# A change to a kernel

A Trainium2 kernel in Tile. Each change is traced through the code before it is run; then its result is given, and at the end why.

## The inputs

From the reference program:

~~~python
D_MODEL = 1024
BATCH = 1
SEQ = 512
DEPTH = 2
GRID_W = 64
CTX_LEN = 256
N_MIXERS = 2
N_LAYERS_A = (DEPTH + N_MIXERS - 1) // N_MIXERS
N_LAYERS_B = DEPTH // N_MIXERS
N_MOD = 6
NORM_EPS = 1e-6
CHUNK = 128
GMLP_WIDTH = 2 * D_MODEL
GMLP_GROUP_CH = 128
GMLP_GROUPS = GMLP_WIDTH // GMLP_GROUP_CH
LN_EPS = 1e-5
RWKV_HEAD = 64
RWKV_HEADS = D_MODEL // RWKV_HEAD
DECAY_LORA = 64
AAA_LORA = 64
GATE_LORA = 160
GN_EPS = 64e-5
N_DIR = 2
N_GROUPS = 4
EXPERTS_PER_GROUP = 8
N_EXPERTS = N_GROUPS * EXPERTS_PER_GROUP
EXPERT_HIDDEN = 512
TOP_K = 2
MOE_BLOCK = 128
HEAD_DIM = 64
BLOCK = 128
A_HEADS = 8
A_KV_HEADS = 2
A_WINDOW = 128
B_HEADS = 8
B_CONFIGS = ((128, 1), (512, 4), (2048, 16))
NUM_BUCKETS = 32
MAX_DISTANCE = 2048
C_HEADS = 16
C_Q_RANK = 256
C_KV_RANK = 128
C_NOPE = 64
C_ROPE = 32
C_V = 64
ROPE_THETA = 10000.0
EPS = 1e-6
A_WIDTH = A_HEADS * HEAD_DIM
A_KV_WIDTH = A_KV_HEADS * HEAD_DIM
B_WIDTH = B_HEADS * HEAD_DIM
AB_WIDTH = A_WIDTH + B_WIDTH
def setup_inputs(seed=0):
    out = dict(first_inputs(seed))
    for name, value in second_inputs(seed + 1).items():
        if name != "x":
            out[name + "_2"] = value
    return out
def setup_inputs(seed=0):
    import zlib
    import numpy as np
    out = dict(_drawn_inputs(seed))
    spreads = {}
    factors = {'ga_b_in': 4.689,
     'ga_ln_g': 3.171,
     'ga_ln_b': 8.0,
     'ga_b_out': 4.057,
     'rw_w1': 6.46,
     'rw_w2': 7.443,
     'rw_a1': 2.755,
     'rw_k_k': 2.849,
     'rw_ln_g': 2.81,
     'rw_ln_b': 8.0,
     'moe_b_grp': 4.407,
     'moe_b_exp': 7.235,
     'norm_w_2': 8.0,
     'ab_sinks_2': 8.0,
     'c_q_norm_2': 8.0,
     'c_kv_norm_2': 8.0,
     'final_norm_2': 2.817}
    for name, (base, spread) in spreads.items():
        noise = np.random.default_rng([zlib.crc32(name.encode()), seed]).standard_normal(out[name].shape)
        drawn = base * np.exp(spread * noise) if base else spread * noise
        out[name] = jnp.asarray(drawn.astype(out[name].dtype))
    for name, factor in factors.items():
        out[name] = (out[name] * factor).astype(out[name].dtype)
    return out
~~~

## The kernel

This version passes the check below. Parts that the changes do not touch are left out, as marked.

~~~python
import math
from contextlib import ExitStack
import numpy as np
import concourse.bass as bass
import concourse.tile as tile
from concourse import mybir
from concourse.masks import make_identity
F32 = mybir.dt.float32
F32R = mybir.dt.float32r
BF = mybir.dt.bfloat16
I32 = mybir.dt.int32
U32 = mybir.dt.uint32
# ... lines 13 to 18 left out
KD = D // P
# ... lines 20 to 32 left out
    K = Ctx()
    nc = tc.nc
    K.tc, K.nc, K.A, K.out, K.es = tc, nc, A, out, es
    c = es.enter_context(tc.tile_pool(name="const", bufs=1))
    K.const = c
    K.ident = c.tile([P, P], F32, name="ident")
    make_identity(nc, K.ident)
    K.nhalf = c.tile([P, 8], F32, name="nhalf")
    nc.vector.memset(K.nhalf, -0.5)
    K.dram = es.enter_context(tc.tile_pool(name="dram", bufs=1, space=DRAM))
    K.nw = 0
    K.was = ExitStack()
# ... lines 45 to 47 left out
def open_wa(K, name, n=4, raw=3, side="left"):
    K.wn = n, raw
    K.wa = K.was.enter_context(K.tc.tile_pool(name=name, bufs=1, side=side))
def half(K, src, h, n=2048, tag="wh"):
# ... lines 52 to 54 left out
def split(nc, x, hi, lo):
    nc.scalar.copy(hi, x)
# ... lines 57 to 59 left out
    def __init__(self, K, src, n=4096, pool=None):
# ... lines 61 to 81 left out
    K.x = pool.tile([P, nt, D], F32, name="xall")
# ... lines 83 to 94 left out
        self.K, self.l, self.p = K, l, p
# ... lines 96 to 108 left out
        K, l, s = self.K, self.l, self.s
# ... lines 110 to 150 left out
def bc_row(K, pool, src, n, tag, bufs=None, name=None):
# ... lines 152 to 154 left out
def mod_row(K, pool, rows, z, vec, tag, bufs=None):
    r = rows[z:z + 1, vec, :]
    return bc_row(K, pool, bass.AP(tensor=r.tensor, offset=r.offset, ap=[[0, P], [1, D]]), D, tag, bufs)
def mod_rows(K, pool, rows, vec, tag, bufs=None):
    r = rows[0:1, vec, :]
    return bc_row(K, pool, bass.AP(tensor=r.tensor, offset=r.offset, ap=[[0, P], [4 * D, 2], [1, D]]), 2 * D, tag, bufs)
def rms_T(K, pool, pp, x, t, rs, dst, tt, scale_shift, ntok=P):
# ... lines 162 to 186 left out
def rms_T2(K, pool, pp, x, rs, dst, tt, scale_shift, xn=None):
# ... lines 188 to 205 left out
def gmlp(K, ada, step, xpool):
    nc, tc, A = K.nc, K.tc, K.A
    col, rows = ada.col, ada.rows
    with tc.tile_pool(name="gm", bufs=1) as s, tc.tile_pool(name="gmt", bufs=2) as s2, \
            tc.tile_pool(name="gmp", bufs=4, space=PSUM) as p, tc.tile_pool(name="gmq", bufs=3, space=PSUM) as q:
# ... lines 211 to 215 left out
        with tc.tile_pool(name="gmh", bufs=1) as sh, ExitStack() as eu:
# ... lines 217 to 219 left out
            with tc.tile_pool(name="gmx", bufs=2) as sx:
# ... lines 221 to 283 left out
        with tc.tile_pool(name="gmo", bufs=2) as so:
            r1 = rows[0:1, GT1, :]
            for nb in range(2):
# ... lines 287 to 291 left out
                for t in range(NT):
                    vh = so.tile([P, 2, 2048], F32R, name="vh")
                    nc.scalar.copy(vh[:, 0, :], v[:, t, :])
# ... lines 295 to 302 left out
def modulated(K, xpool):
    with K.tc.tile_pool(name="ada", bufs=1) as s, K.tc.tile_pool(name="adap", bufs=1, space=PSUM) as p:
# ... lines 305 to 315 left out
def moe(K, l, nt, rows):
# ... lines 317 to 322 left out
    with tc.tile_pool(name="mo", bufs=1, side="right") as s:
# ... lines 324 to 332 left out
        with tc.tile_pool(name="mox", bufs=2) as s2, tc.tile_pool(name="mow", bufs=1) as wb, \
                tc.tile_pool(name="mop", bufs=2, space=PSUM) as p:
# ... lines 335 to 363 left out
        with tc.tile_pool(name="moc", bufs=3, side="right") as s2:
# ... lines 365 to 378 left out
def overflow(K, s, l, nt, hrow, ybuf, ov):
# ... lines 380 to 386 left out
    with tc.If(some > 0):
        with tc.tile_pool(name="ovt", bufs=2) as s2, tc.tile_pool(name="ovp", bufs=1, space=PSUM) as p:
# ... lines 389 to 394 left out
        with tc.For_i(0, NE, 1) as e:
            with tc.tile_pool(name="ovn", bufs=1) as s1:
# ... lines 397 to 399 left out
                with tc.For_i(0, n, 1) as j:
                    with tc.tile_pool(name="ovx", bufs=1) as s2, tc.tile_pool(name="ovq", bufs=2, space=PSUM) as p:
# ... lines 402 to 427 left out
            R = r2.tile([P, P], F16, name="R")
# ... lines 429 to 433 left out
def split_psum(nc, pool, ps, dst):
    nc.scalar.copy(dst[0], ps)
# ... lines 436 to 465 left out
def expert_out(K, s2, p, hT, w):
    nc = K.nc
    yo = s2.tile([P, D], F32, name="yo")
    for h in range(2):
# ... lines 470 to 472 left out
        (nc.vector.tensor_copy if h else nc.scalar.copy)(yo[:, h * 512:(h + 1) * 512], pd)
# ... lines 474 to 479 left out
def route(K, s, l, nt, rows, hrow, idx, wgt):
# ... lines 481 to 484 left out
    with tc.tile_pool(name="ro", bufs=1) as r1, tc.tile_pool(name="rt", bufs=2) as r2, \
            tc.tile_pool(name="rp", bufs=2, space=PSUM) as p:
# ... lines 487 to 509 left out
        for t in range(nt + 1):
# ... lines 511 to 519 left out
            if t > 0:
                u = t - 1
                h2T = r2.tile([P, KD, P], F32, name="h2T")
                for h in range(2):
# ... lines 524 to 526 left out
                        nc.tensor.transpose(pt[:, j, :], h2[u][:, k * P:(k + 1) * P], K.ident)
                    (nc.vector.tensor_copy if h else nc.scalar.copy)(h2T[:, 4 * h:4 * h + 4, :], pt)
                pl = p.tile([P, 36], F32, name="pl")
                for k in range(KD):
                    nc.tensor.matmul(pl, lhsT=h2T[:, k, :], rhs=wr[:, k, :], start=(k == 0), stop=(k == KD - 1))
                nc.vector.tensor_tensor(out=lg[:, u, :], in0=pl, in1=br, op=OP.add)
        nc.vector.tensor_copy(gl[:, :, 0:4], lg[:, :, 0:4])
        gm = r1.tile([P, nt, 8], F32, name="gm")
        gi = r1.tile([P, nt, 8], U32, name="gi")
        grp = r1.tile([P, nt, 1], F32, name="grp")
        for t in range(nt):
            nc.vector.max(gm[:, t, :], gl[:, t, :])
            nc.vector.max_index(gi[:, t, :], gm[:, t, :], gl[:, t, :])
        nc.vector.tensor_copy(grp, gi[:, :, 0:1])
        eg = r1.tile([P, nt, 4], F32, name="eg")
        nc.vector.tensor_tensor(out=eg, in0=lg[:, :, 0:4], in1=gm[:, :, 0:1].to_broadcast([P, nt, 4]), op=OP.subtract)
        nc.scalar.activation(eg, eg, AF.Exp)
        pg = r1.tile([P, nt, 1], F32, name="pgrp")
        nc.vector.tensor_reduce(out=pg, in_=eg, axis=mybir.AxisListType.X, op=OP.add)
        oh = r1.tile([P, nt, 4], F32, name="oh")
        nc.vector.tensor_tensor(out=oh, in0=i32_[:, None, 0:4].to_broadcast([P, nt, 4]),
                                in1=grp.to_broadcast([P, nt, 4]), op=OP.is_equal)
        el = r1.tile([P, nt, 4, EPG], F32, name="el")
        for t in range(nt):
            nc.vector.tensor_tensor(out=el[:, t], in0=lg[:, t, 4:36].rearrange("p (g j) -> p g j", j=EPG),
                                    in1=oh[:, t, :, None].to_broadcast([P, 4, EPG]), op=OP.mult)
        es = r1.tile([P, nt, EPG], F32, name="es")
        nc.vector.tensor_reduce(out=es, in_=el.rearrange("p t g j -> p t j g"), axis=mybir.AxisListType.X, op=OP.add)
        em = r1.tile([P, nt, 8], F32, name="em")
        ei = r1.tile([P, nt, 8], U32, name="ei")
        for t in range(nt):
            nc.vector.max(em[:, t, :], es[:, t, :])
            nc.vector.max_index(ei[:, t, :], em[:, t, :], es[:, t, :])
        d10 = r1.tile([P, nt, 1], F32, name="d10")
        nc.vector.tensor_tensor(out=d10, in0=em[:, :, 1:2], in1=em[:, :, 0:1], op=OP.subtract)
        nc.scalar.activation(d10, d10, AF.Exp)
        den = r1.tile([P, nt, 1], F32, name="den")
        nc.vector.scalar_tensor_tensor(den, d10, 1.0, pg, op0=OP.add, op1=OP.mult)
        nc.vector.reciprocal(wgt[:, :, 0:1], den)
        nc.vector.tensor_tensor(out=wgt[:, :, 1:2], in0=wgt[:, :, 0:1], in1=d10, op=OP.mult)
        ek = r1.tile([P, nt, 2], F32, name="ek")
        nc.vector.tensor_copy(ek, ei[:, :, 0:2])
        nc.vector.scalar_tensor_tensor(ek, grp.to_broadcast([P, nt, 2]), float(EPG), ek, op0=OP.mult, op1=OP.add)
        E = r1.tile([P, 2, nt, NE], F32, name="E")
        for k in range(2):
            nc.vector.tensor_tensor(out=E[:, k], in0=i32_[:, None, :].to_broadcast([P, nt, NE]),
                                    in1=ek[:, :, k:k + 1].to_broadcast([P, nt, NE]), op=OP.is_equal)
        Es = r1.tile([P, nt, NE], F16, name="Es")
        nc.vector.tensor_tensor(out=Es, in0=E[:, 0], in1=E[:, 1], op=OP.add)
        pr = p.tile([P, NT, NE], F32, name="pr", bufs=1)
        for t in range(nt):
            for u in range(t):
                nc.tensor.matmul(pr[:, t, :], lhsT=ones, rhs=Es[:, u, :], start=(u == 0), stop=False)
            nc.tensor.matmul(pr[:, t, :], lhsT=tri, rhs=Es[:, t, :], start=(t == 0), stop=True)
        rk = s.tile([P, 2, nt, 1], F32, name="rk")
        for k in range(2):
            tmp = r2.tile([P, nt, NE], F32, name="rtmp")
            nc.vector.tensor_tensor(out=tmp, in0=E[:, k], in1=pr[:, :nt, :], op=OP.mult)
            nc.vector.tensor_reduce(out=rk[:, k], in_=tmp, axis=mybir.AxisListType.X, op=OP.add)
        EC = s.tile([P, 2, nt, 2, NE], F16, name="EC")
        extra = s.tile([1, NE + 1], I32, name="extra")
        for k in range(2):
            for c in range(2):
                nc.vector.tensor_tensor(out=EC[:, k, :, c, :], in0=E[:, k],
                                        in1=tokid[:, c * k, :, None].to_broadcast([P, nt, NE]), op=OP.mult)
        slots(K, r2, p, nt, rk, EC, i128, idx.rearrange("p (c e) -> p c e", c=2))
        pc = p.tile([1, NE], F32, name="pc", bufs=1)
        for t in range(nt):
            nc.tensor.matmul(pc, lhsT=ones[:, 0:1], rhs=Es[:, t, :], start=(t == 0), stop=(t == nt - 1))
        cn = r1.tile([1, NE], F32, name="cn")
        nc.vector.tensor_copy(cn, pc)
        ex = r1.tile([1, NE + 1], F32, name="ex")
        nc.vector.tensor_scalar(ex[:, :NE], cn, float(P), None, op0=OP.is_gt)
        for j in range(2, nt):
            nc.vector.scalar_tensor_tensor(ex[:, :NE], cn, float(P * j), ex[:, :NE], op0=OP.is_gt, op1=OP.add)
        nc.vector.tensor_reduce(out=ex[:, NE:], in_=ex[:, :NE], axis=mybir.AxisListType.X, op=OP.max)
        nc.vector.tensor_scalar(ex[:, NE:], ex[:, NE:], 1.0, None, op0=OP.min)
        nc.vector.tensor_copy(extra, ex)
    return rk, EC, i128, extra
C = 64
# ... lines 607 to 612 stand in the diff
MU, KKC, KAC, RKC, W0C, A0C = 0, 6, 7, 8, 9, 11
def rwkv_project(K, col, per, right, pp, xpool, kD, kkD, vD):
    nc, tc, A = K.nc, K.tc, K.A
    T = NT * P
    TL = NL * P
    lx = per.tile([P, 2, 2, T], F32R, name="lxT")
    sg = per.tile([P, 2, TL], F32, name="sgT")
    cols = K.rcols
    with tc.tile_pool(name="r1", bufs=1) as sh, ExitStack() as es:
        hT = sh.tile([P, KD, T], F32, name="hT")
        with tc.tile_pool(name="rq", bufs=2, space=PSUM) as q, tc.tile_pool(name="r0", bufs=2) as s2:
            for t in range(NT):
                z = 0 if t < NL else 1
                ss = s2.tile([P, 1], F32, name="ss")
                sumsq(K, s2, K.x[:, t, :], ss)
                rs = rstd_of(K, s2, ss, 1, 1e-6, 1.0 / D)
                rms_T(K, s2, q, K.x, t, rs, hT, t, lambda k: (col[:, z, k, 0:1], col[:, z, k, 1:2]))
        xpool.close()
        xsp = right.enter_context(tc.tile_pool(name="xs", bufs=XS, side="right"))
        open_wa(K, "wa1", 2, 2, "right")
        s = es.enter_context(tc.tile_pool(name="r5", bufs=1))
        def shifted(k):
            h = hT[:, k, :]
            xx = s.tile([P, T], F32, name="xx", bufs=2)
            hl = h[:, :TL].rearrange("p (r w) -> p r w", w=64)
            xl = xx[:, :TL].rearrange("p (r w) -> p r w", w=64)
            if k < 2:
                nc.vector.tensor_tensor(out=xl[:, :, 1:], in0=hl[:, :, :-1], in1=hl[:, :, 1:], op=OP.subtract)
                nc.vector.tensor_scalar(xl[:, :, 0], hl[:, :, 0], -1.0, None, op0=OP.mult)
            elif k < 4:
                nc.vector.tensor_tensor(out=xl[:, :, :-1], in0=hl[:, :, 1:], in1=hl[:, :, :-1], op=OP.subtract)
                nc.vector.tensor_scalar(xl[:, :, 63], hl[:, :, 63], -1.0, None, op0=OP.mult)
            elif k < 6:
                nc.vector.tensor_tensor(out=xl[:, 1:, :], in0=hl[:, :-1, :], in1=hl[:, 1:, :], op=OP.subtract)
                nc.vector.tensor_scalar(xl[:, 0, :], hl[:, 0, :], -1.0, None, op0=OP.mult)
            else:
                nc.vector.tensor_tensor(out=xl[:, :-1, :], in0=hl[:, 1:, :], in1=hl[:, :-1, :], op=OP.subtract)
                nc.vector.tensor_scalar(xl[:, 7, :], hl[:, 7, :], -1.0, None, op0=OP.mult)
            if k < 4:
                nc.vector.tensor_tensor(out=xx[:, TL + 1:], in0=h[:, TL:T - 1], in1=h[:, TL + 1:], op=OP.subtract)
                nc.vector.tensor_scalar(xx[:, TL:TL + 1], h[:, TL:TL + 1], -1.0, None, op0=OP.mult)
            else:
                nc.vector.tensor_tensor(out=xx[:, TL:T - 1], in0=h[:, TL + 1:], in1=h[:, TL:T - 1], op=OP.subtract)
                nc.vector.tensor_scalar(xx[:, T - 1:], h[:, T - 1:], -1.0, None, op0=OP.mult)
            return xx
        def mix(xx, k, j, n):
            o = s.tile([P, T], F32, name="mx", bufs=4)
            nc.vector.scalar_tensor_tensor(o[:, :n], xx[:, :n], cols[:, MU + j, k:k + 1], hT[:, k, :n], op0=OP.mult, op1=OP.add)
            return o
        def halves(k, j, n):
            o = mix(shifted(k), k, j, n)
            t_ = xsp.tile([P, 2, T], F32R, name="xs")
            nc.scalar.copy(t_[:, 0, :n], o[:, :n])
            nc.vector.tensor_tensor(out=t_[:, 1, :n], in0=o[:, :n], in1=t_[:, 0, :n].bitcast(F32), op=OP.subtract)
            return t_
        def ahead(k, j, n, nxt):
            if k + XS - KD < KD:
                nxt.append(halves(k + XS - KD, j, n))
        s4 = es.enter_context(tc.tile_pool(name="r4", bufs=4))
        p = K.rp = pp.enter_context(tc.tile_pool(name="rp", bufs=6, space=PSUM))
        zero = s4.tile([P, 512], BF, name="zero", bufs=1)
        nc.vector.memset(zero, 0.0)
        bones = s4.tile([P, P], F32, name="bones", bufs=1)
        nc.vector.memset(bones, 0.0)
        for h in range(2):
            nc.vector.memset(bones[h * C:(h + 1) * C, h * C:(h + 1) * C], 1.0)
        tiny = s4.tile([P, 1], F32, name="tiny", bufs=1)
        nc.vector.memset(tiny, 1e-12)
        kh = s4.tile([P, KD], F32, name="kh", bufs=1)
        nc.vector.tensor_scalar(kh, cols[:, KKC, :], 0.5, None, op0=OP.mult)
        xv, xk, xr = [], [], []
        for c4 in range(2):
            w = W2(K, A["rw_wk"][c4])
            if c4:
                xv += [halves(k, 3, T) for k in range(XS - KD)]
            ps = [p.tile([P, 512], F32, name="ps", tag="mm") for j in range(4)]
            pr = [p.tile([P, 512], F32, name="ps", tag="mm") for j in range(2)]
            for x in pr:
                nc.tensor.matmul(x, lhsT=zero[:, :P], rhs=zero, start=True, stop=False, skip_group_check=True)
            for k in range(KD):
# ... lines 693 to 701 left out
            for j in range(4):
                c = 4 * c4 + j
                o = s4.tile([P, T], F32, name="ko")
                nc.scalar.copy(o[:, :512], ps[j])
# ... lines 706 to 717 left out
        for nb in range(2):
# ... lines 719 to 727 left out
            for t in range(NT):
                vo = s4.tile([P, T], F32, name="vo", tag="ko")[:, :512]
                (nc.vector.tensor_copy if t % 2 else nc.scalar.copy)(vo, ps[t])
                nc.scalar.dma_start(vD[t * P:(t + 1) * P, nb * 512:(nb + 1) * 512], vo)
        with tc.tile_pool(name="r3", bufs=1) as s3:
# ... lines 733 to 759 left out
            for i, x in enumerate((lw, la)):
                hi = s3.tile([P, T], F32R, name=f"lhi{i}", tag="g1" if i else "lhi")
                nc.vector.tensor_copy(hi, x)
                nc.scalar.copy(lx[:C, i, 0, :], hi[:C].bitcast(F32))
                nc.vector.tensor_copy(lx[:C, i, 1, :], hi[C:].bitcast(F32))
                nc.vector.tensor_tensor(out=x, in0=x, in1=hi.bitcast(F32), op=OP.subtract)
                nc.scalar.copy(lx[C:, i, 0, :], x[:C])
# ... lines 767 to 774 left out
def rwkv_r(K, xr, rD):
    nc, tc, A = K.nc, K.tc, K.A
    so = K.was.enter_context(tc.tile_pool(name="ro", bufs=2, side="right"))
    for c4 in range(2):
# ... lines 779 to 783 left out
        for j in range(4):
            o = so.tile([P, NL * P], F32, name="ro")
            (nc.vector.tensor_copy if j % 2 else nc.scalar.copy)(o, ps[j])
            nc.scalar.dma_start(rD[4 * c4 + j], o)
def two(a, b):
    return bass.AP(tensor=a.tensor, offset=a.offset, ap=[list(a.ap[0]), [b.offset - a.offset, 2], *[list(d) for d in a.ap[1:]]])
def rwkv_scan(K, lx, sg, xr, right, pp, rD, kD, kkD, vD, ygD):
    nc, tc, A = K.nc, K.tc, K.A
    T = NT * P
    TL = NL * P
    with tc.tile_pool(name="sc0", bufs=1) as s0, tc.tile_pool(name="sc1", bufs=1) as s1, ExitStack() as es:
        R = Ctx()
        R.s1, R.s4, R.q, R.tq, R.nq = s1, s1, K.rp, ("pn", "pn"), 2
        R.rows, R.er = ROWS0, nc.vector
        R.tags = dict(MT="ta", XR="tw", sol="tw", Vs="kT")
        R.lx, R.sg, R.rD, R.kD, R.kkD, R.vD, R.ygD = lx, sg, rD, kD, kkD, vD, ygD
        ii = s0.tile([P, C], F32, name="ii")
        nc.gpsimd.iota(ii, pattern=[[1, C]], base=0, channel_multiplier=0, allow_small_or_imprecise_dtypes=True)
        pc = s0.tile([P, 1], F32, name="pc")
        for h in range(2):
            nc.gpsimd.iota(pc[h * C:(h + 1) * C], pattern=[[0, 1]], base=0, channel_multiplier=1,
                           allow_small_or_imprecise_dtypes=True)
        R.id2 = s0.tile([P, C], F32, name="id2")
        nc.vector.tensor_scalar(R.id2, ii, pc, None, op0=OP.is_equal)
        pr = s0.tile([P, 1], F32, name="pr")
        nc.vector.tensor_scalar(pr, pc, -1.0, C - 1.0, op0=OP.mult, op1=OP.add)
        R.mR = s0.tile([P, 2, C], F32, name="mR")
        R.mL = s0.tile([P, 2, C], F32, name="mL")
        nc.vector.tensor_scalar(R.mL[:, 0], ii, pc, None, op0=OP.is_lt)
        nc.vector.tensor_scalar(R.mL[:, 1], ii, pr, None, op0=OP.is_gt)
        nc.vector.tensor_scalar(R.mR[:, 0], ii, pc, None, op0=OP.is_ge)
        nc.vector.tensor_scalar(R.mR[:C, 1], ii[:C], pr[:C], None, op0=OP.is_le)
        nc.vector.tensor_scalar(R.mR[C:, 1], ii[C:], pc[C:], None, op0=OP.is_le)
        R.mT = s0.tile([P, C], F32, name="mT")
        nc.vector.memset(R.mT, 0.0)
        for b in range(4):
            q = slice(32 * b, 32 * b + 32)
            nc.vector.tensor_scalar(R.mT[q, :32], ii[q, 32 * (b % 2):32 * (b % 2) + 32], pc[q], None, op0=OP.is_gt)
            if b % 2 == 0:
                nc.vector.memset(R.mT[q, 32:], 1.0)
        R.smask = s0.tile([P, T], BF, name="smask")
        nc.vector.memset(R.smask, 1.0)
        nc.vector.memset(R.smask.rearrange("p (c t) -> p c t", t=C)[:, :, 0], 0.0)
        R.hsel = head_sel(K, s0, "hsel")
        R.half = s0.tile([P, 6, KD], F32, name="half_c")
        cols = K.rcols
        nc.vector.tensor_scalar(R.half[:, 0:4, :], cols[:, W0C:W0C + 4, :], 0.5, None, op0=OP.mult)
        nc.vector.tensor_scalar(R.half[:, 4, :], cols[:, KAC, :], 0.5, None, op0=OP.mult)
        nc.vector.tensor_scalar(R.half[:, 5, :], cols[:, KAC, :], -0.5, 1.0, op0=OP.mult, op1=OP.add)
        R.RI, R.BK, R.AD, R.XF, R.Zx = [], [], [], [], []
        def operands(s, i):
            t = s.tile([P, 1 + 2 * NCH * 2, C], F32, name=f"BK{i}")
            nc.gpsimd.tensor_copy(t[:, 0, :], R.id2)
            R.BK.append(t)
            t = s.tile([P, 2, NCH, 2, C], F32, name=f"AD{i}")
            nc.gpsimd.memset(t, 0.0)
            R.AD.append(t)
            t = s.tile([P, 2, NCH, P], F32, name=f"XF{i}")
            nc.gpsimd.memset(t, 0.0)
            R.XF.append(t)
        def results(s, i):
            t = s.tile([P, 1 + 16, 2, C], F32, name=f"RI{i}")
            nc.gpsimd.memset(t, 0.0)
            for h in range(2):
                nc.gpsimd.tensor_copy(t[h * C:(h + 1) * C, 0, h, :], R.id2[h * C:(h + 1) * C])
            R.RI.append(t)
            t = s.tile([P, 2, 2, P], F32, name=f"Zx{i}")
            nc.vector.memset(t[C:, :, :, :C], 0.0)
            nc.vector.tensor_copy(t[C:, :, :, C:].rearrange("p a b c -> p (a b) c"), R.id2[C:, None, :].to_broadcast([C, 4, C]))
            R.Zx.append(t)
        operands(s0, 0)
        S = scan_decay(K, R, 0)
        solve(K, R, 0, S)
        rwkv_r(K, xr, rD)
        K.was.close()
        right.close()
        pp.close()
        s0 = es.enter_context(tc.tile_pool(name="sc4", bufs=1))
        R.s4, R.tags = s0, dict(MT="MT", XR="XR", sol="sol", Vs="sol")
        R.s2 = es.enter_context(tc.tile_pool(name="sc2", bufs=2))
        R.s3 = es.enter_context(tc.tile_pool(name="sc3", bufs=2))
        R.q = es.enter_context(tc.tile_pool(name="scq", bufs=1, space=PSUM))
        R.tq, R.nq = ("pp", "pq"), 1
        R.p = es.enter_context(tc.tile_pool(name="scp", bufs=1, space=PSUM))
# ... lines 868 to 883 stand in the diff
    T = NT * P
    def ch(ap_):
        return ap_.rearrange("p (c t) -> p c t", t=C)
    kT = s1.tile([P, T], F32, name="kT")
    nc.scalar.dma_start(kT, R.kD[c])
    w2 = s1.tile([P, 2, 2, P], F32, name="w2c")
    wh = s1.tile([P, 2, 2, P], F32R, name="w2h")
    wl = s1.tile([P, 2, 2, P], F32R, name="w2l")
    for i, nm in enumerate(("rw_w2", "rw_a2")):
        for h in range(2):
            nc.scalar.dma_start(w2[h * C:(h + 1) * C, i], ap(A[nm], c * P, [[D, C], [C * D, 2], [1, P]]))
    split(nc, w2, wh, wl)
# ... lines 896 to 902 stand in the diff
    S.km = km = s1.tile([P, 2, T], F32, name="km")
    L = s1.tile([P, 2, T], F32, name="L")
    S.Wt = Wt = s1.tile([P, 2, T], F32, name="Wt")
    ta = s1.tile([P, 2, T], F32, name="ta")
    for z in range(2):
        tw = s1.tile([P, T], F32, name="tw")
        for i, t_ in enumerate((tw, ta[:, z])):
            for (a, n) in ((0, 512), (512, 256)):
                ps = p.tile([P, 512], F32, name="pp", tag=R.tq[0], bufs=2)
                nc.tensor.matmul(ps[:, :n], lhsT=wh[:, i, z, :], rhs=R.lx[:, i, z, a:a + n], start=True, stop=False)
                nc.tensor.matmul(ps[:, :n], lhsT=wl[:, i, z, :], rhs=R.lx[:, i, z, a:a + n], start=False, stop=True)
                b = R.half[:, 2 * i + z, c:c + 1]
                nc.scalar.activation(t_[:, a:a + n], ps[:, :n], AF.Tanh, bias=b, scale=0.5)
        rv = (lambda t_: t_) if z == 0 else (lambda t_: t_[:, ::-1])
        nc.vector.tensor_scalar(tw, tw, EH, EH, op0=OP.mult, op1=OP.add)
        nc.vector.tensor_tensor_scan(rv(L[:, z]), R.smask, rv(tw), 0.0, OP.mult, OP.add)
        nc.scalar.activation(Wt[:, z], L[:, z], AF.Exp)
        nc.scalar.activation(L[:, z], L[:, z], AF.Exp, scale=-1.0)
        nc.scalar.activation(km[:, z], ta[:, z], AF.Identity, scale=R.half[:, 4, c:c + 1], bias=R.half[:, 5, c:c + 1])
        nc.gpsimd.tensor_tensor(out=km[:, z], in0=km[:, z], in1=kT, op=OP.mult)
        nc.vector.scalar_tensor_tensor(ta[:, z], ta[:, z], 1.0, kkh, op0=OP.add, op1=OP.mult)
    for z in range(2):
        rv = (lambda t_: t_) if z == 0 else (lambda t_: t_[:, :, ::-1])
        kc, wc, iw = rv(ch(kkh)), rv(ch(Wt[:, z])), ch(L[:, z])
        nc.vector.scalar_tensor_tensor(BK[:, z, :, 0, :], rv(ch(ta[:, z])), -2.0, rv(iw), op0=OP.mult, op1=OP.mult)
        for h in range(2):
            hs = slice(h * C, (h + 1) * C)
            nc.vector.tensor_tensor(out=AD[hs, z, :, h, 1:], in0=kc[hs, :, 1:], in1=wc[hs, :, :C - 1], op=OP.mult)
            nc.scalar.copy(AD[hs, z, :, h, 0], kc[hs, :, 0])
            nc.scalar.copy(S.WL[:, z, :, h], wc[hs, :, C - 1])
        nc.gpsimd.tensor_tensor(out=BK[:, z, :, 1, :], in0=ch(km[:, z]), in1=iw, op=OP.mult)
    S.MT = MT = R.s4.tile([P, C, 32], F32, name="MT", tag=R.tags["MT"])
    nc.gpsimd.memset(MT[:, :, 2 * NCH:], 0.0)
    for a in range(0, NCH, 4):
        ps = p.tile([P, 4, 2, C], F32, name="pp", tag=R.tq[0], bufs=2)
        for i in range(4):
            for b in range(4):
                z, g = divmod(b, 2)
                t = AD[:, z, a + i]
                t = two(t[:, :, 32 * g:32 * g + 32], t[:, :, 32 - 32 * g:64 - 32 * g]).rearrange("p g h t -> p h g t")
                nc.tensor.matmul(ps[32 * b:32 * b + 32, i], lhsT=BK[:, z, a + i, 0, 32 * g:32 * g + 32], rhs=t,
                                 start=True, stop=True, tile_position=(0, 32 * b))
        nc.vector.tensor_tensor(out=MT[:, :, 2 * a:2 * a + 8].rearrange("p t b -> p b t"), in0=ps.rearrange("p c h t -> p (c h) t"),
                                in1=R.mT[:, None, :].to_broadcast([P, 8, C]), op=OP.mult)
    return S
def scan_r(K, R, c, S):
# ... lines 949 to 955 stand in the diff
    for z in range(2):
        for h in range(2):
            hs = slice(h * C, (h + 1) * C)
            R.er.tensor_tensor(out=RH[hs, z, :, h, :], in0=rT.rearrange("p (c t) -> p c t", t=C)[hs],
                                    in1=S.Wt[:, z].rearrange("p (c t) -> p c t", t=C)[hs, :8, :], op=OP.mult)
    bsum = S.km[:, 0, :TL]
    R.er.tensor_tensor(out=bsum, in0=S.km[:, 0, :TL], in1=S.km[:, 1, :TL], op=OP.add)
    nc.vector.scalar_tensor_tensor(bsum, rT, K.rcols[:, RKC, c:c + 1], bsum, op0=OP.mult, op1=OP.mult)
    pb = p.tile([P, 512], F32, name="pb", tag=R.tq[1], bufs=R.nq)
    for t in range(NL):
        nc.tensor.matmul(pb[:, 2 * t:2 * t + 2], lhsT=bsum[:, t * P:(t + 1) * P], rhs=R.hsel, start=True, stop=True)
    S.bon = s2.tile([P, NL, 2], F32, name="bon")
# ... lines 968 to 974 stand in the diff
    def flat(t_):
        return t_.rearrange("p a b -> p (a b)")
    M = s1.tile([P, 32, 32], F32, name="Mx", tag="MX")
    nc.vector.transpose(flat(M), flat(MT[:, :32]))
    M = M.rearrange("p t s -> p s t")
    X = s1.tile([P, 32, 32], F32, name="Xx")
    nc.gpsimd.memset(flat(X), 0.0)
    nc.gpsimd.memset(flat(X)[:, 0:1024:33], 1.0)
    for e, r0, r1, nm in ((nc.vector, 0, R.rows, "sol"), (nc.gpsimd, R.rows, 31, "sop")):
        for u in range(r0, 31):
            n, m = min(u + 1, r1) - r0, 31 - u
            tmp = (s1 if r0 else R.s4).tile([P, 128 if r0 else 256], F32, name=nm, tag=R.tags.get(nm, nm))
            tv = tmp[:, :n * m].rearrange("p (a b) -> p a b", b=m)
            e.tensor_tensor(out=tv, in0=X[:, r0:r0 + n, u:u + 1].to_broadcast([P, n, m]),
                            in1=M[:, u:u + 1, u + 1:].to_broadcast([P, n, m]), op=OP.mult)
            e.tensor_tensor(out=X[:, r0:r0 + n, u + 1:], in0=X[:, r0:r0 + n, u + 1:], in1=tv, op=OP.add)
    XL = s1.tile([P, 32, 32], F32, name="XL", tag="MX")
    XR = R.s4.tile([P, 32, 32], F32, name="XR", tag=R.tags["XR"])
    nc.vector.transpose(flat(XR), flat(X))
    nc.vector.transpose(XL, X.rearrange("p r t -> p t r"))
    XLh = XL[:, :, :2 * NCH].rearrange("p t (c h) -> p h c t", h=2)
# ... lines 996 to 1002 stand in the diff
        for j in range(NCH):
            for z in range(2):
                nc.tensor.matmul(pv[q(2 * z + 1), j, :], lhsT=MT[q(2 * z), 32:, 2 * j + h], rhs=XR[q(2 * z), :, 2 * j + h],
                                 start=True, stop=True)
        for z in range(2):
            (nc.vector.tensor_copy if z else nc.scalar.copy)(V[q(2 * z + 1), h], pv[q(2 * z + 1)])
    for h in range(2):
        px = p.tile([P, NCH, 32], F32, name="px", tag=R.tq[1], bufs=R.nq)
        for j in range(NCH):
            for z in range(2):
                nc.tensor.matmul(px[q(2 * z), j, :], lhsT=V[q(2 * z + 1), h, j, :], rhs=XL[q(2 * z + 1), :, 2 * j + h],
                                 start=True, stop=True)
        for z in range(2):
            (nc.vector.tensor_copy if z else nc.scalar.copy)(XF[q(2 * h), z, :, q(2 * h + 1)], px[q(2 * z)])
def scan_chain(K, R, c, S):
    nc = K.nc
    s2, s3, p = R.s2, R.s3, R.p
    TL = NL * P
    BKI, BK, RI, RH, AD, XF, WL = S.BKI, S.BK, S.RI, S.RH, S.AD, S.XF, S.WL
    S.Y = Y = s2.tile([P, NL, P], F32, name="Y", bufs=1)
    v0 = R.vD[0:1, c * P:(c + 1) * P]
    def vsrc(tok, dims):
        return bass.AP(tensor=v0.tensor, offset=v0.offset + tok * D, ap=dims)
    S.vsrc = vsrc
    def new_sv(g):
        t_ = s3.tile([P, 2, SVN, P], F32, name="SV", bufs=2)
        for z, j in ((0, (SVN * g + 8) % NCH), (1, NCH - SVN - SVN * g)):
            nc.sync.dma_start(t_[C:, z], vsrc(j * C, [[D, C], [C * D, SVN], [1, P]]))
        return t_
    SV = new_sv(0)
    nc.gpsimd.memset(SV[:C, 0, 0], 0.0)
    nc.gpsimd.memset(SV[:C, 1, SVN - 1], 0.0)
    for i in range(NCH):
        lat = i >= 4
        nq = P if lat else C
        sl = ((i + 8) % NCH, NCH - 1 - i)
        vs = (i % SVN, SVN - 1 - i % SVN)
        pa = p.tile([P, 2, P], F32, name="pA")
        for z in range(2):
            nc.tensor.matmul(pa[:, z, :], lhsT=AD[:, z, sl[z]].rearrange("p h t -> p (h t)"),
                             rhs=two(BKI[:, 0, :], BK[:, z, sl[z], 1, :]), start=True, stop=True)
        SC2 = s3.tile([P, 2, P], F32, name="SC2")
        nc.scalar.copy(SC2[:, :, :C], pa[:, :, :C])
        nc.vector.tensor_tensor(out=SC2[:, :, C:], in0=pa[:, :, C:], in1=R.mL, op=OP.mult)
        ps = p.tile([P, 2, 2, 2, C], F32, name="pS")
        for z in range(2):
            rhs = two(RI[:, 0], RH[:, z, sl[z]]) if lat else RI[:, 0]
            nc.tensor.matmul(ps[:, z] if lat else ps[:, z, 0], lhsT=BK[:, z, sl[z]].rearrange("p o t -> p (o t)"),
                             rhs=rhs, start=True, stop=True)
        SCB = s3.tile([P, 2, 2, 2, C], F32, name="SCB")
        nc.scalar.copy(SCB[:, :, 0], ps[:, :, 0])
        if lat:
            nc.vector.tensor_tensor(out=SCB[:, :, 1], in0=ps[:, :, 1],
                                    in1=R.mR[:, :, None, :].to_broadcast([P, 2, 2, C]), op=OP.mult)
        pz = p.tile([P, 2, P], F32, name="pz")
        for z in range(2):
            nc.tensor.matmul(pz[:, z, :], lhsT=XF[:, z, sl[z], :], rhs=SC2[:, z, :], start=True, stop=True)
        Zx = R.Zx[i % 2]
        for h in range(2):
            nc.scalar.copy(Zx[:C, h], pz[h * C:(h + 1) * C])
        pg = p.tile([P, 2, 2, P], F32, name="pG")
        for h in range(2):
            for z in range(2):
                nc.tensor.matmul(pg[:, h, z, :nq], lhsT=Zx[:, h, z, :], rhs=SCB[:, z, :2 if lat else 1, h, :], start=True, stop=True)
        G = s3.tile([P, 2, 2, P], F32, name="G")
        nc.vector.tensor_tensor(out=G[:C, :, :, :C].rearrange("p h z t -> p (h z) t"),
                                in0=pg[:C, :, :, :C].rearrange("p h z t -> p (h z) t"),
                                in1=R.id2[:C, None, :].to_broadcast([C, 4, C]), op=OP.add)
        if lat:
            for h in range(2):
                hs = slice(h * C, (h + 1) * C)
                nc.vector.tensor_tensor(out=G[:C, h, :, C:], in0=pg[:C, h, :, C:],
                                        in1=two(RH[hs, 0, sl[0], h], RH[hs, 1, sl[1], h]), op=OP.add)
        nc.scalar.copy(G[C:, :, :, :nq], pg[C:, :, :, :nq])
        py = p.tile([P, 2, P], F32, name="pY")
        for z in range(2):
            for h in range(2):
                nc.tensor.matmul(py[:nq, z, h * C:(h + 1) * C], lhsT=G[:, h, z, :nq],
                                 rhs=SV[:, z, vs[z], h * C:(h + 1) * C], start=True, stop=True)
        if i + 1 < NCH:
# ... lines 1083 to 1087 left out
        if lat:
            for z in range(2):
                j = sl[z]
                o = Y[(j % 2) * C:(j % 2 + 1) * C, j // 2, :]
                if (z == 0) == (j < 4):
                    nc.scalar.copy(o, py[C:, z, :])
                else:
                    nc.vector.tensor_tensor(out=o, in0=py[C:, z, :], in1=o, op=OP.add)
def scan_finish(K, R, c, S):
# ... lines 1097 to 1107 left out
    nc.scalar.copy(gate, pgt)
# ... lines 1109 to 1135 left out
    nc.scalar.copy(yg, pt.rearrange("p t q -> p (t q)"))
    nc.sync.dma_start(R.ygD[c], yg)
def rwkv_out(K, xp, xD, ygD, rows):
    nc, tc, A = K.nc, K.tc, K.A
    load_x(K, xp, xD, NL)
    with tc.tile_pool(name="wo1", bufs=1) as s, tc.tile_pool(name="wo2", bufs=3) as s2, \
            tc.tile_pool(name="wop", bufs=4, space=PSUM) as p:
# ... lines 1143 to 1159 left out
def rwkv(K, col, rows, xpool, xp_next):
# ... lines 1161 to 1171 left out
    with tc.tile_pool(name="rper", bufs=1) as per, ExitStack() as right, ExitStack() as pp:
        K.rcols = per.tile([P, 13, KD], F32, name="rcols")
# ... lines 1174 to 1204 left out
    K.nc.vector.scalar_tensor_tensor(out, x, rs, g, op0=OP.mult, op1=OP.mult)
def norm_hT(K, s, gcol):
    tc = K.tc
    hT = s.tile([P, 2, KD, NL * P], F32R, name="hT")
    with tc.tile_pool(name="nh", bufs=2) as s2, tc.tile_pool(name="nhp", bufs=2, space=PSUM) as q:
# ... lines 1210 to 1217 left out
def early(K):
    nc, tc, A = K.nc, K.tc, K.A
    K.csD = K.dram.tile([P, NL, 2, 16], F32, name="csD")
    with tc.tile_pool(name="an", bufs=1) as sa:
# ... lines 1222 to 1225 left out
    K.taD = K.dram.tile([P, 4096], F32, name="taD")
    K.t4D = K.dram.tile([P, 1024], F32, name="t4D")
    with tc.tile_pool(name="bb", bufs=1) as b1, tc.tile_pool(name="bp", bufs=2, space=PSUM) as p:
# ... lines 1229 to 1255 left out
def swa(K):
# ... lines 1257 to 1259 left out
    with tc.tile_pool(name="sw", bufs=1) as s:
# ... lines 1261 to 1264 left out
        with tc.tile_pool(name="sh", bufs=1) as sh:
# ... lines 1266 to 1272 left out
            with tc.tile_pool(name="s2", bufs=2) as s2, tc.tile_pool(name="sp", bufs=2, space=PSUM) as p:
# ... lines 1274 to 1277 left out
                S = swa_scores(K, R, order[0])
                for i, j in enumerate(order):
                    nxt = swa_scores(K, R, order[i + 1]) if i < 7 else None
                    swa_out(K, R, j, S)
                    S = nxt
        with tc.tile_pool(name="so", bufs=1) as so, tc.tile_pool(name="op", bufs=4, space=PSUM) as p:
# ... lines 1284 to 1291 left out
def swa_keys(K, ps, dst):
    nc = K.nc
    for h in range(2):
        x = ps[h * C:(h + 1) * C]
        for u in range(2):
            d = dst[u * C:(u + 1) * C, h]
            nc.scalar.copy(d[:, 0], x)
            nc.vector.tensor_tensor(out=d[:, 1], in0=x, in1=d[:, 0].bitcast(F32), op=OP.subtract)
def swa_kv(K, R):
# ... lines 1301 to 1304 left out
    nc.scalar.copy(vT, projT(K, R, w, P, 256))
# ... lines 1306 to 1319 left out
    nc.scalar.dma_start(R.vb[1], bass.AP(tensor=v0.tensor, offset=v0.offset, ap=[[4 * 512, P], [512, 4], [1, 512]]))
def swa_scores(K, R, j):
    nc, A, s, p = K.nc, K.A, R.s, R.p
    TL = NL * P
    S = Ctx()
    B = j >= 4
    if B or j % 2 == 0:
        R.wq = W2(K, A["ab_w_q"][j - 2 if B else j // 2], 2048)
# ... lines 1328 to 1341 left out
    S.e = e = s.tile([P, 3, 2, 4, P], F32, name="e")
# ... lines 1343 to 1373 left out
    S.wt = wt = s.tile([P, nu, 2], F32, name="wt", tag="wtB" if B else "wtA")
# ... lines 1375 to 1406 left out
def swa_out(K, R, j, S):
# ... lines 1408 to 1411 left out
        R.wz = W2(K, K.A["ab_w_z"][j // 2], 2048)
# ... lines 1413 to 1419 left out
    for u in range(8 if B else 4):
# ... lines 1421 to 1432 left out
        (nc.vector.tensor_copy if n % 2 else nc.scalar.copy)(PT[:, :2 * nk], pt[:, :2 * nk])
# ... lines 1434 to 1487 left out
def mla(K):
    nc, tc, A = K.nc, K.tc, K.A
    TL = NL * P
    with tc.tile_pool(name="ml", bufs=1) as s:
        R = Ctx()
        R.s = s
        gc = s.tile([P, KD], F32, name="gc")
        nc.scalar.dma_start(gc, A["norm_w_col"][1])
        R.zs = s.tile([P, KD, TL], F32, name="zs")
        R.kp = s.tile([96, TL], F32, name="kp")
        R.mk = s.tile([P, TL], F32, name="mk")
# ... lines 1499 to 1501 left out
        K.cs = s.tile([P, NL, 2, 16], F32, name="cs")
        nc.scalar.dma_start(K.cs, K.csD)
        R.qn = s.tile([P, 3], F32, name="qn")
        nc.scalar.dma_start(R.qn, A["c_norm_col"])
        R.cT = s.tile([P, 2, 3, TL], F32R, name="cT", tag="e", bufs=2)
        with tc.tile_pool(name="m1", bufs=1) as s1:
            mla_in(K, R, norm_hT(K, s1, gc))
        with tc.tile_pool(name="m4", bufs=1) as s1:
# ... lines 1510 to 1513 left out
            with tc.tile_pool(name="a2", bufs=2) as s2, tc.tile_pool(name="ap", bufs=2, space=PSUM) as p:
                S = mla_scores(K, R, s2, p, 0)
                for j in range(8):
                    nxt = mla_scores(K, R, s2, p, j + 1) if j < 7 else None
                    mla_out(K, R, s2, p, j, S)
                    S = nxt
        with tc.tile_pool(name="so", bufs=1) as so, tc.tile_pool(name="zp", bufs=4, space=PSUM) as p:
# ... lines 1521 to 1523 left out
def mla_in(K, R, hs):
    nc, tc, A = K.nc, K.tc, K.A
    with tc.tile_pool(name="m2", bufs=2) as s2, \
            tc.tile_pool(name="mp", bufs=4, space=PSUM) as p, tc.tile_pool(name="mq", bufs=2, space=PSUM) as q:
# ... lines 1528 to 1560 left out
def mla_qkv(K, R):
# ... lines 1562 to 1566 left out
    with tc.tile_pool(name="m3", bufs=1) as s2, \
            tc.tile_pool(name="mp2", bufs=4, space=PSUM) as p, tc.tile_pool(name="mq2", bufs=2, space=PSUM) as q:
        wk = W2(K, A["c_w_kvb"], 2048)
        wq = [W2(K, A["c_w_qb"][k], 1536) for k in range(2)]
        for h in range(0, 16, 4):
            (nc.vector.tensor_copy if h % 8 else nc.scalar.copy)(k96[64:96, h:h + 4, :], R.kp[64:96, None, :].to_broadcast([32, 4, TL]))
        for t in range(NL):
            ts = slice(t * P, (t + 1) * P)
            qt = s2.tile([P, 1536], F32, name="qt")
            for nb in range(3):
# ... lines 1577 to 1579 left out
                (nc.vector.tensor_copy if nb % 2 else nc.scalar.copy)(qt[:, nb * 512:(nb + 1) * 512], ps)
# ... lines 1581 to 1583 left out
            for h2 in range(2 * t, 2 * t + 2):
# ... lines 1585 to 1587 left out
                nc.scalar.copy(k96[:C, 2 * h2 + 1, :], ps[C:])
            for nb in range(2):
                ps = p.tile([P, 512], F32, name="ps", tag="mm")
                mm3(nc, ps, c2(2, ts), wk(D + nb * 512, 512), True, True)
                nc.scalar.copy(v[:, t, nb * 512:(nb + 1) * 512], ps)
            for g in range(4):
# ... lines 1594 to 1597 left out
                (nc.vector.tensor_copy if g % 2 else nc.scalar.copy)(q96[:, 4 * g:4 * g + 4, ts], pt[:96])
# ... lines 1599 to 1622 left out
def mla_out(K, R, s2, p, j, e):
# ... lines 1624 to 1626 left out
    for b in range(NL):
        for i0 in range(0, b + 1, 2):
# ... lines 1629 to 1636 left out
            (nc.vector.tensor_copy if n % 2 else nc.scalar.copy)(PT[:, :2 * ni], pt[:, :2 * ni])
# ... lines 1638 to 1643 left out
def final_norm(K, g, dst=None):
    nc, tc = K.nc, K.tc
    with tc.tile_pool(name="fn", bufs=2) as s2:
# ... lines 1647 to 1720 left out
        K = setup(es, tc, A, out)
# ... lines 1722 to 1734 left out
def kernel(**inputs):
# ... lines 1736 to 1745 left out
    return r.results[0]["out_0"]
~~~

## The check

Each version is built for the chip and then run in the instruction-level simulator with its race detector on. The run must end, and the outputs must be finite and agree with the reference within bounds. A version can fail by a data race, a semaphore race, a deadlock, NaN or inf, wrong values, a read of memory that it has not written, or a refusal by the build. The simulator fills memory that was never written with NaN and refuses most reads of bytes that still belong to an earlier tile. Tile gives a tile its slot at its first write; tiles of one tag take their slots in the order in which the code first writes them, while other ready work may be reordered; a deadlock over slots is found when the kernel is built. The race detector takes semaphore waits and drains, with what follows from them, as order. Queue order serves between TensorE's matmuls and transposes, except in the row-tile case below; on another engine it does not order a compute instruction's write after an earlier compute instruction's read, whatever the distance. It also counts as data races, when nothing orders them, two engines on one PSUM bank and 32-partition quadrant, reads included; two matmuls from different row tiles of one tiling mode into one bank and quadrant; and two Pool instructions in which different Q7 cores both read or both write the same 16 partitions, the cores being counted from each operand's start partition. A wait on an engine's compute instruction covers its earlier compute instructions. Most reads of SBUF or PSUM bytes last written under another tensor's name are refused, padding included.

## Change 1, to the kernel above

~~~diff
--- before.py
+++ after.py
@@ -607,6 +607,7 @@
 NCH = 12
 ROWS = 10
 SVN = 2
+NB = 2
 ROWS0 = 13
 XS = 9
 EH = -0.5 * math.exp(-0.5)
@@ -868,16 +869,20 @@
         results(s0, 0)
         scan_r(K, R, 0, S)
         R.rows, R.er = ROWS, nc.gpsimd
-        operands(s0, 1)
-        results(s0, 1)
+        for i in range(1, NB):
+            operands(s0, i)
+            results(s0, i)
+        nxt = scan_decay(K, R, 1)
         for c in range(KD):
             if c + 1 < KD:
-                nxt = scan_decay(K, R, c + 1)
                 solve(K, R, c + 1, nxt)
+            if c + 2 < KD:
+                nn = scan_decay(K, R, c + 2)
+            if c + 1 < KD:
                 scan_r(K, R, c + 1, nxt)
             scan_chain(K, R, c, S)
             scan_finish(K, R, c, S)
-            S = nxt
+            S, nxt = nxt, nn
 def scan_decay(K, R, c):
     nc, A = K.nc, K.A
     s1, p = R.s1, R.q
@@ -896,7 +901,7 @@
     kkh = s1.tile([P, T], F32, name="kkh")
     nc.scalar.dma_start(kkh, R.kkD[c])
     S = Ctx()
-    S.BKI, S.AD = R.BK[c % 2], R.AD[c % 2]
+    S.BKI, S.AD = R.BK[c % NB], R.AD[c % NB]
     S.BK = BK = S.BKI[:, 1:, :].rearrange("p (z c o) t -> p z c o t", z=2, o=2)
     AD = S.AD
     S.WL = s1.tile([C, 2, NCH, 2], F32, name="WL", bufs=2)
@@ -949,7 +954,7 @@
     nc = K.nc
     s1, s2, p = R.s4, R.s2, R.q
     TL = NL * P
-    S.RI = R.RI[c % 2]
+    S.RI = R.RI[c % NB]
     S.RH = RH = S.RI[:, 1:].rearrange("p (z c) h t -> p z c h t", z=2)
     rT = s1.tile([P, TL], F32, name="rT")
     nc.scalar.dma_start(rT, R.rD[c])
@@ -968,7 +973,7 @@
     nc.vector.tensor_copy(S.bon, pb[:, :8].rearrange("p (t h) -> p t h", h=2))
 def solve(K, R, c, S):
     nc, s1, p = K.nc, R.s1, R.q
-    S.XF = XF = R.XF[c % 2]
+    S.XF = XF = R.XF[c % NB]
     MT = S.MT
     def q(b):
         return slice(32 * b, 32 * b + 32)
@@ -996,7 +1001,7 @@
     for z in range(2):
         for h in range(2):
             for g in range(2):
-                nc.scalar.copy(XF[q(2 * h + g), z, :, q(2 * h + g)], XLh[q(2 * z + g), h])
+                nc.vector.tensor_copy(XF[q(2 * h + g), z, :, q(2 * h + g)], XLh[q(2 * z + g), h])
     V = R.s4.tile([P, 2, NCH, 32], F32, name="Vs", tag=R.tags["Vs"])
     for h in range(2):
         pv = p.tile([P, NCH, 32], F32, name="pv", tag=R.tq[1], bufs=R.nq)
~~~

### Trace

**Step 1. The hunks.**
- Hunk 1 adds `NB = 2`, a Python constant.
- Hunk 2 builds operand and result sets for `i in range(1, NB)`, which is i = 1 only. It issues `scan_decay(K, R, 1)` before the loop. Inside, `scan_decay(c + 2)` stands between `solve(c + 1)` and `scan_r(c + 1)`, ahead of `scan_chain(c)`. The handover becomes `S, nxt = nxt, nn`.
- Hunk 3 indexes `R.BK` and `R.AD` by `c % NB`.
- Hunk 4 indexes `R.RI` by `c % NB`.
- Hunk 5 indexes `R.XF` by `c % NB`.
- Hunk 6 moves eight XF block copies from ScalarE to VectorE.

**Step 2. Names and loop ends.** KD = 1024/128 = 8. Is `nn` bound before use? At c=0, 0+2 < 8, so it is bound to S2. At c=5 it becomes S7. At c=6 the condition 8 < 8 is false and `nn` stays S7; the handover gives S = S7 and nxt = S7. At c=7 neither guard runs, and chain and finish take S7. The Python bookkeeping is right, and each S object reaches the chain of its own number.

**Step 3. Allocation.** `range(1, NB)` makes one more set, so R.BK, R.AD, R.XF, R.RI and R.Zx hold two tiles each, as before. `Zx = R.Zx[i % 2]` still finds both. The s0 pool does not grow, and no new tag appears.

**Step 4. Index expressions.** With NB = 2, `c % NB` equals `c % 2`, so hunks 3, 4 and 5 change no address by themselves. What counts is how many groups are live at once. Before, decay(c+1) filled set (c+1)%2 while chain(c) still needed set c%2, which made two live groups. Now decay(c+2) comes before chain(c), so groups c, c+1 and c+2 are live together.

**Step 5. First trip, BK and AD.** Before the loop, decay(0) fills BK[0] and AD[0], and solve(0) and scan_r(0) follow. Then decay(1) fills BK[1] and AD[1]. At c=0:
- solve(1) reads MT of group 1 and writes XF[1].
- decay(2) takes `R.BK[c % NB], R.AD[c % NB]` with c=2, which is index 0. It runs `scalar_tensor_tensor(BK[:, z, :, 0, :], ...)` and `gpsimd.tensor_tensor(out=BK[:, z, :, 1, :], ...)` for both z. It also writes `AD[hs, z, :, h, 1:]` and `AD[hs, z, :, h, 0]`.
- scan_r(1) writes RH in RI[1].
- chain(0) reads `AD[:, z, sl[z]]` and `BK[:, z, sl[z]]` through S0.BKI = R.BK[0] and S0.AD = R.AD[0].

Does anything give group 2 another tile? No: BK0 and AD0 are persistent tiles appended once by `operands`, not fresh pool tiles per call. Tile records dependencies in code order, so the chain's reads become reads after decay(2)'s writes. They are ordered, which rules out a race here, but the bytes belong to channel group 2.

**Step 6. What chain(0) computes.** At i=0, sl = (8, 11). `pa` is AD of group 2 against id2 and BK of group 2. `pz` multiplies that by XF[0], the inverse solved from group 0. At i=4, the first latent trip, sl = (0, 7), and `ps` pairs BK of group 2 with RH of group 0 in RI[0]. V comes from `c * P` with c=0, and S0.WL is group 0's own tile. At i=11 the mixture is the same. Y(0) therefore combines two channel groups' keys and decays.

**Step 7. Middle and last trips.** At c=3, decay(5) overwrites index 1 before chain(3). At c=5, decay(7) overwrites index 1 before chain(5). At c=6 no new decay runs and BK[0] still holds group 6; at c=7 BK[1] holds group 7. Groups 0 to 5 are corrupted, and groups 6 and 7 keep their own operands.

**Step 8. RI and XF.** RI[0] is next written by scan_r(2) at c=1, after chain(0) in code. XF[0] is next written by solve(2), also at c=1. These two sets are still double-buffered correctly.

**Step 9. Can slots deadlock before values matter?** km and Wt have one slot each in s1. decay(2)'s km and Wt need group 1's released, whose last reader is scan_r(1), now later in code. Does scan_r(1) need decay(2)? It takes rT from R.s4, RI[1], `bon` with two slots in s2, and `pb` under tag "pq". decay(2) uses only "pp" in PSUM and MT in R.s4, so scan_r(1) is ready work that can go ahead. No cycle forms.

**Step 10. WL, `bufs=2`.** WL(0), WL(1) and WL(2) contend for two slots. WL(2)'s first write waits for WL(0), whose visible later user is chain(0). chain(0) needs decay(2)'s BK and AD writes, by step 5. Do those need WL(2)? The BK inputs are ta, L and km; the AD inputs are kkh and Wt. None reads WL. The copy `nc.scalar.copy(S.WL[...])` can be held while the z=1 ScalarE copy into AD goes ahead, since ready work may be reordered. The graph is acyclic, but it leans on that freedom, so a deadlock stays a secondary risk. Wt(3) waits for the WL(2) copy, hence for chain(0), which does not depend on decay(3). The WL lines inside chain and the tags in scan_finish are left out.

**Step 11. MT.** MT(2) in R.s4 needs MT(1) released. Its readers are in solve(1), which precedes decay(2) in code, so this closes.

**Step 12. The VectorE copies.** They copy fp32 SBUF to SBUF, one tensor input, 32 partitions, with output quadrant 2h+g and input quadrant 2z+g. The Trainium skill's VectorE page warns of a hang only for two SBUF tensor inputs in different quadrants; one input is legal. The sources are XL blocks that `nc.vector.transpose(XL, ...)` has written, and Tile supplies the waits.

**Step 13. Finite or not?** The tiles are written, so no unwritten bytes are read. Exponentials from unmatched groups meet: `iw` of group 2 against Wt and WL of group 0. EH is about -0.303, so each step decays at most 0.607 in the exponent and 64 steps at most about 38.8. One product stays inside fp32, but growth over 12 chunks could in principle overflow. Finite wrong numbers look likelier.

**Step 14. Weighing.** The certain fault on every schedule is that decay(c+2) overwrites BK and AD before chain(c) reads them, for c = 0 to 5. Forecast: the build succeeds, the accesses are ordered, and the outputs differ from the reference. Behind that stand a slot deadlock over WL, km or Wt, and an overflow to inf.

Verdict before the run: it gives wrong values (chance of passing: 2 in 100).

### Result

The version produced NaN or inf.

~~~text
NonfiniteError: pY_13127 has 158 nonfinite elements, 0.96435546875%
~~~

## Trying a fix

Step 5 found the overwrite: decay(c+2) refills R.BK and R.AD at index c % 2 before chain(c) reads them. Steps 6 and 13 lead to pY_13127, a product tile of `scan_chain`, whose 158 nonfinite elements (0.96435546875% of 16384) show that the mismatched decays did overflow. The repair orders those writes after the chain.

~~~diff
--- before.py
+++ after.py
@@ -855,4 +855,5 @@
         operands(s0, 0)
         S = scan_decay(K, R, 0)
+        scan_keys(K, R, S)
         solve(K, R, 0, S)
         rwkv_r(K, xr, rD)
@@ -874,4 +875,5 @@
             results(s0, i)
         nxt = scan_decay(K, R, 1)
+        scan_keys(K, R, nxt)
         for c in range(KD):
             if c + 1 < KD:
@@ -882,4 +884,6 @@
                 scan_r(K, R, c + 1, nxt)
             scan_chain(K, R, c, S)
+            if c + 2 < KD:
+                scan_keys(K, R, nn)
             scan_finish(K, R, c, S)
             S, nxt = nxt, nn
@@ -927,4 +931,12 @@
         nc.gpsimd.tensor_tensor(out=km[:, z], in0=km[:, z], in1=kT, op=OP.mult)
         nc.vector.scalar_tensor_tensor(ta[:, z], ta[:, z], 1.0, kkh, op0=OP.add, op1=OP.mult)
+    S.kkh, S.L, S.ta = kkh, L, ta
+    return S
+def scan_keys(K, R, S):
+    nc, p = K.nc, R.q
+    BK, AD, km, Wt = S.BK, S.AD, S.km, S.Wt
+    kkh, L, ta = S.kkh, S.L, S.ta
+    def ch(ap_):
+        return ap_.rearrange("p (c t) -> p c t", t=C)
     for z in range(2):
         rv = (lambda t_: t_) if z == 0 else (lambda t_: t_[:, :, ::-1])
~~~

The loads, tanh, scan and exponentials of group c+2 stay before chain(c). `scan_keys` writes BK, AD, WL and MT after it and before solve(c+2), so two sets suffice and SBUF does not grow. kkh, L and ta live longer, but their next writers come after `scan_keys` in code. The km and Wt slots still wait for scan_r(c+1), an order that already built. A slot conflict with left-out lines of `scan_finish` remains the main risk. Chance of passing: 82 in 100.

The patched version passed the check.

The run confirms that moving the BK and AD writes behind the chain cures the fault; the patched version was not run on a chip. The loads, tanh, scan and exponentials stay ahead of `scan_chain`, while the BK, AD, WL and MT writes give up that lead. No conflict with the left-out lines of `scan_finish` appeared. The try reads the message as "show that the mismatched decays did overflow"; it shows only nonfinite elements, and overflow is the likely route. The VectorE copies were not tested alone.

## Why change 1 failed

The deciding rule comes from the code: two fixed sets cannot hold three live groups. In the original kernel decay(c+1) wrote the other set, so the set of group c stayed intact until its chain had read it. Ordering the accesses does not help when the order itself puts the overwrite first. A chip would be harmed too, since the program itself orders the overwrite before the read.

The trace in hindsight. Steps 5 to 7 found the cause; the ranking of the outcomes in steps 13 and 14 went wrong. Step 13 says "One product stays inside fp32" and "Finite wrong numbers look likelier". The first sentence holds for one factor, which it bounded at 38.8. The step also named growth over 12 chunks as possible, but it did not multiply the exponent over the chunks before it ranked overflow behind finite wrong values.

The printed code pointed the other way: `for i in range(NCH)` with `NCH = 12` carries a state, BK holds the inverse decay of one group and WL the decay of another, and at the bound of 38.8 per chunk three chunks give 3 × 38.8 = 116.4, already above 88.7, where the exponent of fp32 ends. This made overflow a strong candidate, though the exact values were not computable by hand and the lines of `scan_chain` under `if i + 1 < NCH:` are left out.

The deadlock kept as a risk in steps 10 and 14 did not occur: the version was built and ran as far as a `pY` value. The patched version lacks the WL part of that concern, because chain(0) precedes the WL(2) write in its code. It keeps the km and Wt order of step 9, and it passed.

To carry over. When a producer is moved one group further ahead, count the live groups against the modulus of its fixed buffers. If mismatched groups meet in a recurrence whose factors are paired exp(+) and exp(-) scalings, multiply the uncancelled exponent over the steps before choosing finite wrong values over overflow.
